# Main expert rounds regrouped into cycles of three, with one extra expert block per cycle transposed on VectorE instead of TensorE

A Trainium2 kernel in raw Bass, reviewed for correctness before it was run.

## The reference

~~~python
import math
import jax, jax.numpy as jnp
from jax import lax
import numpy as np
D_MODEL = 1024
BATCH = 1
SEQ = 256
DEPTH = 1
GRID_W = 64
WIN_H = 8
WIN_W = 16
NA_HEADS = 8
NA_HEAD_DIM = 64
NA_WIDTH = NA_HEADS * NA_HEAD_DIM
SG_GROUPS = 4
SG_GROUP_DIM = 128
SG_WIDTH = SG_GROUPS * SG_GROUP_DIM
SG_CHUNK = 128
IN_COLS = 3 * NA_WIDTH + 2 * SG_WIDTH + 2 * D_MODEL
PEER_HEADS = 8
PEER_N_KEYS = 128
PEER_N_EXPERTS = PEER_N_KEYS * PEER_N_KEYS
PEER_KEY_DIM = 256
PEER_HALF = PEER_KEY_DIM // 2
PEER_TOPK = 16
PEER_BLOCK = 128
DN_ALPHA = (2 * DEPTH) ** 0.25
DN_BETA = (8 * DEPTH) ** -0.25
LN_EPS = 1e-5
kernel_name = "hybrid_natten_sgu_peer_deepnorm"
def layer_norm(x, g, b):
    xf = x.astype(jnp.float32)
    mu = jnp.mean(xf, axis=-1, keepdims=True)
    xc = xf - mu
    var = jnp.mean(xc * xc, axis=-1, keepdims=True)
    y = xc * lax.rsqrt(var + LN_EPS)
    return (y * g.astype(jnp.float32) + b.astype(jnp.float32)).astype(x.dtype)
def neighbourhood_attention(q, k, v, rpb):
    b, s, h, dh = q.shape
    rows = s // GRID_W
    kh = min(WIN_H, rows)
    kw = WIN_W
    qg = q.reshape(b, rows, GRID_W, h, dh)
    kg = k.reshape(b, rows, GRID_W, h, dh)
    vg = v.reshape(b, rows, GRID_W, h, dh)
    cols = np.arange(GRID_W)
    col_start = np.clip(cols - kw // 2, 0, GRID_W - kw)
    col_idx = col_start[:, None] + np.arange(kw)[None, :]
    dc = col_idx - cols[:, None] + (WIN_W - 1)
    scale = dh ** -0.5
    def row_block(r):
        rs = jnp.clip(r - kh // 2, 0, rows - kh)
        q_r = lax.dynamic_index_in_dim(qg, r, axis=1, keepdims=False)
        k_r = lax.dynamic_slice_in_dim(kg, rs, kh, axis=1)[:, :, col_idx]
        v_r = lax.dynamic_slice_in_dim(vg, rs, kh, axis=1)[:, :, col_idx]
        dr = rs + jnp.arange(kh) - r + (WIN_H - 1)
        bias = rpb[:, dr[None, :, None], dc[:, None, :]]
        logits = jnp.einsum('bqhd,bkqwhd->bhqkw', q_r, k_r).astype(jnp.float32) * scale
        logits = logits + bias.astype(jnp.float32)[None]
        p = jax.nn.softmax(logits.reshape(b, h, GRID_W, kh * kw), axis=-1)
        p = p.reshape(b, h, GRID_W, kh, kw).astype(v.dtype)
        return jnp.einsum('bhqkw,bkqwhd->bqhd', p, v_r)
    out = lax.map(row_block, jnp.arange(rows))
    return out.transpose(1, 0, 2, 3, 4).reshape(b, s, h * dh)
def spatial_gating(u, v, norm_g, norm_b, w_s, b_s):
    b, s, _ = u.shape
    n = s // SG_CHUNK
    v = layer_norm(v, norm_g, norm_b)
    vc = v.reshape(b, n, SG_CHUNK, SG_GROUPS, SG_GROUP_DIM)
    mixed = jnp.einsum('gpq,bnqgc->bnpgc', w_s, vc) + b_s.T[None, None, :, :, None]
    return u * mixed.reshape(b, s, SG_WIDTH)
def peer_layer(x, wq, subkeys1, subkeys2, u_tab, v_tab):
    b, s, d = x.shape
    xb = x.reshape(b * s // PEER_BLOCK, PEER_BLOCK, d)
    def block(xt):
        q = (xt @ wq).reshape(PEER_BLOCK, PEER_HEADS, PEER_KEY_DIM)
        s1 = jnp.einsum('thd,nd->thn', q[..., :PEER_HALF], subkeys1).astype(jnp.float32)
        s2 = jnp.einsum('thd,nd->thn', q[..., PEER_HALF:], subkeys2).astype(jnp.float32)
        v1, i1 = lax.top_k(s1, PEER_TOPK)
        v2, i2 = lax.top_k(s2, PEER_TOPK)
        cand = (v1[..., :, None] + v2[..., None, :]).reshape(PEER_BLOCK, PEER_HEADS, PEER_TOPK * PEER_TOPK)
        vals, pos = lax.top_k(cand, PEER_TOPK)
        e1 = jnp.take_along_axis(i1, pos // PEER_TOPK, axis=-1)
        e2 = jnp.take_along_axis(i2, pos % PEER_TOPK, axis=-1)
        ids = e1 * PEER_N_KEYS + e2
        g = jax.nn.softmax(vals, axis=-1)
        a = jnp.einsum('td,thkd->thk', xt, u_tab[ids])
        hid = (jax.nn.gelu(a.astype(jnp.float32)) * g).astype(xt.dtype)
        return jnp.einsum('thk,thkd->td', hid, v_tab[ids])
    return lax.map(block, xb).reshape(b, s, d)
def setup_inputs(seed: int = 0) -> dict:
    key = jax.random.key(seed)
    ks = jax.random.split(key, 20)
    f32 = jnp.float32
    nrm = lambda k, shp, sc: jax.random.normal(k, shp, f32) * sc
    L = DEPTH
    return {
        "x": nrm(ks[0], (BATCH, SEQ, D_MODEL), 1.0),
        "w_in": nrm(ks[1], (L, D_MODEL, IN_COLS), D_MODEL ** -0.5),
        "na_rpb": nrm(ks[2], (L, NA_HEADS, 2 * WIN_H - 1, 2 * WIN_W - 1), 0.1),
        "sg_norm_g": 1.0 + nrm(ks[3], (L, SG_WIDTH), 0.02),
        "sg_norm_b": nrm(ks[4], (L, SG_WIDTH), 0.02),
        "sg_spatial_w": nrm(ks[5], (L, SG_GROUPS, SG_CHUNK, SG_CHUNK), SG_CHUNK ** -0.5),
        "sg_spatial_b": 1.0 + nrm(ks[6], (L, SG_GROUPS, SG_CHUNK), 0.02),
        "w_branch_na": nrm(ks[7], (L, NA_WIDTH, D_MODEL), NA_WIDTH ** -0.5),
        "w_branch_sg": nrm(ks[8], (L, SG_WIDTH, D_MODEL), SG_WIDTH ** -0.5),
        "w_out": nrm(ks[9], (L, D_MODEL, D_MODEL), DN_BETA * D_MODEL ** -0.5),
        "ln1_g": 1.0 + nrm(ks[10], (L, D_MODEL), 0.02),
        "ln1_b": nrm(ks[11], (L, D_MODEL), 0.02),
        "peer_wq": nrm(ks[12], (L, D_MODEL, PEER_HEADS * PEER_KEY_DIM), D_MODEL ** -0.5),
        "peer_subkeys1": nrm(ks[13], (L, PEER_N_KEYS, PEER_HALF), PEER_HALF ** -0.5),
        "peer_subkeys2": nrm(ks[14], (L, PEER_N_KEYS, PEER_HALF), PEER_HALF ** -0.5),
        "peer_u": nrm(ks[15], (L, PEER_N_EXPERTS, D_MODEL), D_MODEL ** -0.5),
        "peer_v": nrm(ks[16], (L, PEER_N_EXPERTS, D_MODEL), DN_BETA),
        "ln2_g": 1.0 + nrm(ks[17], (L, D_MODEL), 0.02),
        "ln2_b": nrm(ks[18], (L, D_MODEL), 0.02),
    }
def reference(x, w_in, na_rpb, sg_norm_g, sg_norm_b, sg_spatial_w, sg_spatial_b,
              w_branch_na, w_branch_sg, w_out, ln1_g, ln1_b, peer_wq, peer_subkeys1,
              peer_subkeys2, peer_u, peer_v, ln2_g, ln2_b):
    b, s, _ = x.shape
    splits = np.cumsum([NA_WIDTH, NA_WIDTH, NA_WIDTH, SG_WIDTH, SG_WIDTH, D_MODEL]).tolist()
    for l in range(DEPTH):
        proj = x @ w_in[l]
        q, k, v, su, sv, ga, gb = jnp.split(proj, splits, axis=-1)
        hd = (b, s, NA_HEADS, NA_HEAD_DIM)
        y_na = neighbourhood_attention(q.reshape(hd), k.reshape(hd), v.reshape(hd), na_rpb[l])
        y_sg = spatial_gating(jax.nn.gelu(su), jax.nn.gelu(sv), sg_norm_g[l], sg_norm_b[l],
                              sg_spatial_w[l], sg_spatial_b[l])
        merged = jax.nn.sigmoid(ga) * (y_na @ w_branch_na[l]) + jax.nn.sigmoid(gb) * (y_sg @ w_branch_sg[l])
        x = layer_norm(DN_ALPHA * x + merged @ w_out[l], ln1_g[l], ln1_b[l])
        y_peer = peer_layer(x, peer_wq[l], peer_subkeys1[l], peer_subkeys2[l], peer_u[l], peer_v[l])
        x = layer_norm(DN_ALPHA * x + y_peer, ln2_g[l], ln2_b[l])
    return x
_drawn_inputs = setup_inputs
def setup_inputs(seed=0):
    import zlib
    import numpy as np
    out = dict(_drawn_inputs(seed))
    spreads = {}
    factors = {'na_rpb': 2.869,
     'sg_norm_g': 3.716,
     'sg_norm_b': 3.712,
     'sg_spatial_b': 3.512,
     'ln2_g': 2.87,
     'ln2_b': 2.903}
    for name, (base, spread) in spreads.items():
        noise = np.random.default_rng([zlib.crc32(name.encode()), seed]).standard_normal(out[name].shape)
        drawn = base * np.exp(spread * noise) if base else spread * noise
        out[name] = __import__('jax').numpy.asarray(drawn.astype(out[name].dtype))
    for name, factor in factors.items():
        out[name] = (out[name] * factor).astype(out[name].dtype)
    return out
~~~

## The kernel before

This version passed the check below.

Parts that the change does not touch are left out, as marked.

~~~python
import math
import concourse.bass as bass
from concourse import mybir
F32 = mybir.dt.float32
F32R = mybir.dt.float32r
U32 = mybir.dt.uint32
ALU = mybir.AluOpType
ACT = mybir.ActivationFunctionType
AX_X = mybir.AxisListType.X
P = 128
D = 1024
T = 256
TB = T // P
KD = D // P
HEADS, DH = 8, 64
GRID_W, ROWS = 64, T // 64
WIN_H, WIN_W = 8, 16
RPB_W = 2 * WIN_W - 1
RPB_H = 2 * WIN_H - 1
W5 = 512
KW = W5 // P
GROUPS = 4
PH = 8
NK = 128
TOPK = 16
HALF = TOPK // 2
PAIRS = TOPK + (TOPK - 1) * HALF
SLOTS = PH * TOPK
ALPHA = 2.0 ** 0.25
EPS = 1e-5
LOWEST = -3.0e38
MASKED = -1.0e30
NB = NK
NPRE = 44
GROUP = 4
ROUNDS = (NB - NPRE) // GROUP
BODY = 4
AHEAD = 2
FILLS = 24
FILL_BLOCK = NB - FILLS
ZEROS = 512
STARTING = 15
NORMING = 30
ZERO_DMAS = 16
ZERO_AT = {c: 2 if c in (7, 9, 11, 13) else 1 for c in range(4, 16)}
CHUNKS = ["q", "k", "v", "sv", "su", "ga0", "ga1", "gb0", "gb1", "sg", "na", "o0", "o1", "w0", "w1", "w2", "w3"]
COL0 = {"q": 0, "k": W5, "v": 2 * W5, "su": 3 * W5, "sv": 4 * W5,
        "ga0": 5 * W5, "ga1": 6 * W5, "gb0": 7 * W5, "gb1": 8 * W5}
NHC = 2 * len(CHUNKS)
JOBS = []
for _c, _n in enumerate(CHUNKS):
    if _n in ("na", "sg"):
        JOBS += [(_n + "0", [2 * _c]), (_n + "1", [2 * _c + 1])]
    else:
        JOBS.append((_n, [2 * _c, 2 * _c + 1]))
JOB = {n: j for j, (n, _) in enumerate(JOBS)}
JOB_OF_HC = {h: j for j, (_, hs) in enumerate(JOBS) for h in hs}
LAST_HC = {j: hs[-1] for j, (_, hs) in enumerate(JOBS)}
HC = {n: 2 * c for c, n in enumerate(CHUNKS)}
BIAS_HEADS = ((0, 2), (2, 5), (5, HEADS))
BIAS_RUN = (ROWS - 1) * RPB_W + GRID_W
ATT0 = HC["v"] + 2
MIX0 = HC["sv"] + 5
YSGT0 = MIX0 + 3
OUT_PARTS = [(0, 0, D), (1, 0, D // 2), (1, D // 2, D // 2)]
PICKS_AT = {HC["w1"]: [0, 1], HC["w1"] + 1: [2], HC["w2"] + 1: [3, 4], HC["w3"]: [5]}
ROUTE_AT = {HC["w2"]: 0, HC["w3"] + 1: 1}
PICKED = 6
BATCHES = ((0, 1, 0, 1), (1, 2, 0, 1), (0, 2, 1, 2), (0, 2, 2, 4), (0, 2, 4, 6), (0, 2, 6, 8))
EARLY = len(ROUTE_AT)
ORDER = [(0, 0, 0, 16), (1, 0, 0, 16), (0, 1, 0, 16), (1, 1, 0, 16), (0, 2, 0, 16), (1, 2, 0, 8), (0, 3, 0, 16),
         (1, 2, 8, 16), (0, 4, 0, 16), (1, 3, 0, 16), (0, 5, 0, 16), (1, 4, 0, 16), (0, 6, 0, 16), (1, 5, 0, 16),
         (0, 7, 0, 16), (1, 6, 0, 16), (1, 7, 0, 16)]
MOST_HEADS = 2
PICK_COST = (1.5, 1.5, 2.3)
# ... lines 76 to 79 left out
def pick_costs(n):
    return sum(PICK_COST[m % 3] for m in range(PICKED, n))
def batch_costs(n):
    return pick_costs(6 * BATCHES[n - 1][3]) + sum(route_cost(b[3] - b[2]) for b in BATCHES[EARLY:n])
ALL_COST = batch_costs(len(BATCHES))
def splits_by(cost):
    return int((NPRE - 2) * cost / ALL_COST + 1e-6)
EXP_AFTER = [min(NPRE, 3 + splits_by(batch_costs(n) + pick_costs(6 * BATCHES[n][3]) - pick_costs(6 * BATCHES[n - 1][3])))
             for n in range(EARLY, len(BATCHES))]
Q = 32
NQ = P // Q
def free(ap, *dims, start=0):
    return bass.AP(ap.tensor, ap.offset + start, [list(ap.ap[0]), *[list(d) for d in dims]])
def hybrid_block(nc, x, w_in, na_rpb, sg_norm_g, sg_norm_b, sg_spatial_w, sg_spatial_b, w_branch_na,
# ... lines 94 to 150 left out
    H = sb("H", [P, NK * T], 25 * K1)
    u_raw = sb("u_raw", [P, 4, D], 153 * K1)
    uT_hi = sb("uT_hi", [P, 4, KD, P], 169 * K1, F32R)
    uT_lo = sb("uT_lo", [P, 4, KD, P], 185 * K1, F32R)
    uT_raw = sb("uT_raw", [P, 4, KD, P], 185 * K1)
# ... lines 156 to 182 left out
    ps = nc.psum_tensor("ps", [P, 8, 512], F32).__enter__()
    weights = nc.dram_tensor("expert_weights", (NB * P, T), F32)
    table = weights.ap()
    table_cells = table.rearrange("e t -> (e t)").unsqueeze(1)
    def block_of(n):
        return NB - NPRE // 2 + n if n < NPRE // 2 else n - NPRE // 2
    def acc(j):
        return ps[:, 2 * (j % 2):2 * (j % 2) + 2, :].rearrange("p a b -> p (a b)")
    names = ["x_in0", "x_in1", "rpb_in0", "rpb_in1", "rpb_in2", "ws_in", "bs_in", "sgn_in", "ln1_in", "sk_in", "ln2_in",
# ... lines 192 to 198 left out
             "g_fill_in0", "g_fill_in1", "g_fill_in2", "g_fill_in3", "fill_hid", "fill_done",
             "u_in0", "u_in1", "u_in2", "u_in3", "v_in0", "v_in1", "v_in2", "v_in3", "u_read", "u_turned", "uT_hi_done", "uT_lo_done", "v_hi_done",
             "v_lo_done", "a_done", "act_done", "hid_done", "hid_m", "hid_h", "y_first", "y_half", "y_done", "out_ready",
             "stored", "dve"]
    s = {n: nc.semaphore(n).__enter__() for n in names}
# ... lines 204 to 233 left out
    def _(sp):
# ... lines 235 to 241 left out
        for c, n in enumerate(CHUNKS):
# ... lines 243 to 257 left out
            if c == 2:
                sp.dma_start(bsT, sg_spatial_b[0].rearrange("g p -> p g"),
                             allow_slow_non_contiguous=True).then_inc(s["bs_in"], 16)
                sp.dma_start(sgn_g[:], sg_norm_g[0:1, :].broadcast_to([P, W5])).then_inc(s["sgn_in"], 16)
                sp.dma_start(sgn_b[:], sg_norm_b[0:1, :].broadcast_to([P, W5])).then_inc(s["sgn_in"], 16)
            for n in range(ZERO_AT.get(c, 0)):
                zero_part(sum(ZERO_AT.get(before, 0) for before in range(c)) + n)
            if c == 5:
                sp.dma_start(ln1g[:], ln1_g[0:1, :].broadcast_to([P, D])).then_inc(s["ln1_in"], 16)
                sp.dma_start(ln1b[:], ln1_b[0:1, :].broadcast_to([P, D])).then_inc(s["ln1_in"], 16)
                sp.dma_start(ln1gT, ln1_g[0].rearrange("(p k) -> p k", k=KD)).then_inc(s["ln1T_in"], 16)
                sp.dma_start(ln1bT, ln1_b[0].rearrange("(p k) -> p k", k=KD)).then_inc(s["ln1T_in"], 16)
        def load_u(b, slot):
            sp.dma_start(u_raw[:, slot, :], u_dram[bass.ds(b * P, P), :]).then_inc(s[f"u_in{slot}"], 16)
        def load_u_squares(b, slot):
            rows = u_dram[bass.ds(b * P, P), :].rearrange("(c i) (a m) -> a i c m", c=NQ, a=NQ)
            for a in range(NQ):
                sp.dma_start(u_raw[a * Q:(a + 1) * Q, slot, :].rearrange("p (c m) -> p c m", c=NQ), rows[a]) \
                    .then_inc(s[f"u_in{slot}"], 16)
        def load_v(b, slot):
            sp.dma_start(v_raw[:, slot, :], v_dram[bass.ds(b * P, P), :]).then_inc(s[f"v_in{slot}"], 16)
        def load_g_second(b, slot):
            sp.dma_start(g_in[:, slot, P:T], table[bass.ds(b * P, P), P:T]).then_inc(s[f"g_in{slot}"], 16)
        def load_fill(f):
            b, place = FILL_BLOCK + (f - GROUP) % FILLS, f % GROUP
            sp.dma_start(g_fill[:, place, :], table[b * P:(b + 1) * P, 0:P]).then_inc(s[f"g_fill_in{place}"], 16)
            load_v(b, place)
        def load_g(b, slot):
            sp.dma_start(g_in[:, slot, :], table[bass.ds(b * P, P), :]).then_inc(s[f"g_in{slot}"], 16)
        sp.wait_ge(s["mrg_lo_done"], 2)
        for n in range(2):
            load_u(block_of(n), n)
        for n in range(2, NPRE):
            sp.wait_ge(s["u_read"], n - 1)
            load_u(block_of(n), n % 2)
        sp.wait_ge(s["u_read"], NPRE - 1)
        load_u(block_of(NPRE), 0)
        sp.wait_ge(s["u_read"], NPRE)
        for k in range(1, GROUP):
            load_u_squares(block_of(NPRE + k), k)
        with sp.Fori(0, ROUNDS - 1) as i:
            sp.wait_ge(s["u_read"], i + (NPRE + 1))
            load_u(GROUP * i + block_of(NPRE + GROUP), 0)
            for k in range(1, GROUP):
                sp.wait_ge(s["u_turned"], (GROUP - 1) * i + k)
                load_u_squares(GROUP * i + block_of(NPRE + GROUP + k), k)
        sp.wait_ge(s["scattered0"], 16 * SLOTS)
        sp.wait_ge(s["u_read"], NPRE + ROUNDS)
        load_fill(0)
        for k in range(1, GROUP):
            sp.wait_ge(s["u_turned"], (GROUP - 1) * (ROUNDS - 1) + k)
            load_fill(k)
        for f in range(GROUP, FILLS):
            sp.wait_ge(s["fill_done"], f - GROUP + 1)
            load_fill(f)
        for k in range(BODY):
            sp.wait_ge(s["fill_done"], FILLS - GROUP + k + 1)
            load_v(k if k < 3 else FILL_BLOCK, k)
            if k == 1:
                sp.wait_ge(s["scattered1"], 16 * SLOTS)
                for b in range(BODY - 1):
                    load_g(b, b)
                load_g_second(FILL_BLOCK, BODY - 1)
        for m in range(AHEAD):
            sp.wait_ge(s["v_lo_done"], 2 * (m + 1))
            load_v(m + 3, m)
        def next_inputs(i, g_blocks, v_blocks, ahead=BODY):
            for k in range(BODY):
                sp.wait_ge(s["hid_done"], BODY * i + (k + 1))
                (load_g_second if k == 3 and g_blocks is mixed else load_g)(g_blocks(i, k + BODY), k)
                if k >= ahead:
                    continue
                sp.wait_ge(s["v_lo_done"], 2 * BODY * i + 2 * (k + 1 + AHEAD))
                load_v(v_blocks(i, k + 4 + AHEAD), (k + AHEAD) % BODY)
        def mixed(i, k):
            return i + k // BODY + FILL_BLOCK if k % BODY == 3 else 3 * i + (k - k // BODY)
        def whole(i, k):
            return BODY * i + (k - FILLS)
        with sp.Fori(0, FILLS - 2) as i:
            next_inputs(i, mixed, mixed)
        next_inputs(FILLS - 2, mixed, lambda i, k: mixed(i, k) if k < 2 * BODY else whole(i, k))
        with sp.Fori(FILLS - 1, NB // BODY - 2) as i:
            next_inputs(i, whole, whole)
        next_inputs(NB // BODY - 2, whole, whole, BODY - AHEAD)
        sp.dma_start(ln2g[:], ln2_g[0:1, :].broadcast_to([P, D])).then_inc(s["ln2_in"], 16)
        sp.dma_start(ln2b[:], ln2_b[0:1, :].broadcast_to([P, D])).then_inc(s["ln2_in"], 16)
        for n, (b, c, w) in enumerate(OUT_PARTS):
            sp.wait_ge(s["out_ready"], n + 1)
# ... lines 346 to 348 left out
    def _(pool):
# ... lines 350 to 354 left out
        pool.iota(iota[:], [[1, P]], base=0, channel_multiplier=0,
                  allow_small_or_imprecise_dtypes=True).then_inc(s["ident_ready"], 1)
        pool.wait_ge(s["ident_ready"], 2)
        pool.memset(eps, EPS).then_inc(s["ident_ready"], 1)
        pool.wait_ge(s["ident_ready"], 3)
        pool.iota(column, [[P, TB]], base=0, channel_multiplier=1,
                  allow_small_or_imprecise_dtypes=True).then_inc(s["zero_set"], 1)
        pool.wait_ge(s["zero_set"], 1)
        pool.memset(zeros[:], 0.0).then_inc(s["zero_set"], 1)
# ... lines 364 to 410 left out
    def _(act):
# ... lines 412 to 424 left out
        def evacuate(j):
# ... lines 426 to 428 left out
            if name in ("q", "k", "v"):
                dst = {"q": qT, "k": kT, "v": v_sb}[name]
                free_acc(act.activation(dst[:].rearrange("p a b -> p (a b)"), a, ACT.Copy), j)
            elif name[0] == "g":
                i = j - JOB["ga0"]
                dst = gates[:, 4 * i:4 * i + 4, :].rearrange("p a b -> p (a b)")
                free_acc(act.activation(dst, a, ACT.Tanh, scale=0.5), j)
            elif name in ("sv", "su"):
                dst = sv_sb if name == "sv" else su_sb
                free_acc(act.activation(dst[:].rearrange("p a b -> p (a b)"), a, ACT.Gelu_apprx_tanh), j)
            elif name in ("w0", "w1", "w2", "w3"):
                i = int(name[1])
                if i >= 2:
# ... lines 442 to 472 left out
        def copy_scores(h0, h1):
            act.wait_ge(s["key_scores"], h1)
            act.activation(sc[:, h0:h1].rearrange("p a b c d -> p (a b c d)"),
                           ps[:, 4 + h0 % 2:5 + (h1 - 1) % 2, :].rearrange("p a b -> p (a b)"),
                           ACT.Copy).then_inc(s["sc_copied"], 1)
        def round_uT(read, banks, dst):
            act.wait_ge(s["u_read"], read + 1)
            act.activation(dst.rearrange("p a b -> p (a b)"), ps[:, banks:banks + 2, :].rearrange("p a b -> p (a b)"),
                           ACT.Copy).then_inc(s["uT_hi_done"], 1)
# ... lines 482 to 486 left out
        for hc in range(NHC + 2):
# ... lines 488 to 506 left out
            for j in range(len(JOBS)):
                if LAST_HC[j] == hc - 1 and not JOBS[j][0].startswith(("na", "sg", "o")):
                    evacuate(j)
            if hc == 3:
# ... lines 511 to 528 left out
                               scale=0.5).then_inc(s["mrg_hi_done"], 1)
            if hc == NHC - 1:
                act.wait_ge(s["x1_ready"], TB)
                for n in range(2):
                    round_uT(n, 6 - 4 * n, uT_hi[:, n])
            if hc == HC["w0"]:
                sqrt_var(1, TB)
                act.wait_ge(s["shift_ready"], 1)
                act.activation(xres[:, 1, :], xres[:, 1, :], ACT.Identity, bias=shift, scale=rstd[:, 1:2]) \
                    .then_inc(s["second_normed"], 1)
                act.wait_ge(s["ln1T_in"], 32)
                for k in range(KD):
                    act.wait_ge(s["tp_done"], 6 + k // 2 + 1)
                    act.activation(x1T[:, k, :], ps[:, 4 + k // 2, k % 2 * T:(k % 2 + 1) * T], ACT.Identity,
                                   bias=ln1bT[:, k:k + 1], scale=ln1gT[:, k:k + 1]).then_inc(s["x1T_done"], 1)
            if HC["w0"] + 3 <= hc and (hc - HC["w0"] - 3) % 2 == 0 and (hc - HC["w0"] - 3) // 2 < 4:
                i = (hc - HC["w0"] - 3) // 2
                copy_scores(2 * i + (i == 0), 2 * i + 2)
            if ROUTE_AT.get(hc) == 1:
                route_exp(1)
        def gelu(n, bank, b):
            act.wait_ge(s["a_done"], n + 1)
            act.activation(H[:, bass.ds(b * T, T)], ps[:, bank, 0:T], ACT.Gelu_apprx_tanh) \
                .then_inc(s["act_done"], 1)
        def round_turned(turned, slot):
            act.wait_ge(s["u_turned"], turned)
            act.activation(uT_hi[:, slot].rearrange("p a b -> p (a b)"),
                           uT_raw[:, slot].rearrange("p a b -> p (a b)"), ACT.Copy).then_inc(s["uT_hi_done"], 1)
        for n in range(NPRE):
            if n + 2 <= NPRE:
                round_uT(n + 2, 6 - 4 * (n % 2), uT_hi[:, (n + 2) % 4])
                for batch, after in enumerate(EXP_AFTER, EARLY):
                    if after == n + 2:
                        route_exp(batch)
            else:
                round_turned(1, 1)
            gelu(n, n % 2, block_of(n))
        def main_step(i, k, tail):
            if k < 2:
                round_turned((GROUP - 1) * i + (k + 2), k + 2)
            elif not tail:
                if k == 2:
                    round_uT(i + (NPRE + 1), 6, uT_hi[:, 0])
                else:
                    round_turned((GROUP - 1) * i + GROUP, 1)
            else:
                pass
            gelu(GROUP * i + (NPRE + k), 4 + k % 2, GROUP * i + block_of(NPRE + k))
        def round_v(m, k, landed):
            act.wait_ge(s[f"v_in{k}"], landed)
            for d in range(2):
                act.activation(v_hi[:, k, d * 512:(d + 1) * 512], v_raw[:, k, d * 512:(d + 1) * 512],
                               ACT.Copy).then_inc(s["v_hi_done"], 1)
        act.wait_ge(s["route_done"], len(BATCHES))
        with act.Fori(0, ROUNDS - 1) as i:
            for k in range(GROUP):
                main_step(i, k, False)
        for k in range(GROUP):
            main_step(ROUNDS - 1, k, True)
        for k in range(BODY):
            round_v(k, k, 16 * (FILLS // GROUP) + 16)
        with act.Fori(1, NB // BODY) as i:
            for k in range(BODY):
                act.wait_ge(s["y_done"], BODY * i + (k - 3))
                round_v(BODY * i + k, k, 16 * i + (16 * (FILLS // GROUP) + 16))
        for t in range(TB):
            act.wait_ge(s["ln_var"], 2 * TB + t + 1)
            act.activation(rstd[:, t:t + 1], mv[:, 2 * t + 1:2 * t + 2], ACT.Sqrt, bias=eps).then_inc(s["ln_std"], 1)
    @block.vector
    def _(dve):
        ch = Chain(dve, s["dve"])
        def split_act(first_tp, first_hi):
            for g in range(4):
                dve.wait_ge(s["act_hi_done"], first_hi + g + 1)
                dst = act_lo[:, 2 * g:2 * g + 2, :].rearrange("p a b -> p (a b)")
                hi = act_hi[:, 2 * g:2 * g + 2, :].rearrange("p a b -> p (a b)").bitcast(F32)
                dve.tensor_tensor(dst, ps[:, 4 + g, :], hi, ALU.subtract).then_inc(s["act_lo_done"], 1)
        def row_stats(src, t, q):
            ch.step(dve.bn_stats(stats[:, 12 * t + 6 * q:12 * t + 6 * q + 6], src[:, t, 512 * q:512 * q + 512]))
        def means_and_variances(parts):
            ch.wait()
            for t in range(TB):
                dve.bn_aggr(mv[:, 2 * t:2 * t + 2], stats[:, 12 * t:12 * t + 6 * parts]).then_inc(s["ln_var"], 1)
        def normed(n, src, g, b, dst, done, gb_in, parts):
            dve.wait_ge(gb_in, 32)
            dve.wait_ge(s["ln_var"], TB * (n + 1))
            for t in range(TB):
                ch.step(dve.scalar_tensor_tensor(dst[:, t, :], src[:, t, :], mv[:, 2 * t:2 * t + 1], g[:],
                                                 ALU.subtract, ALU.mult))
                if t == 0:
                    dve.wait_ge(s["ln_std"], n + 1)
                    ch.step(dve.reciprocal(rstd[:, 0:TB], rstd[:, 0:TB]))
                ch.wait()
                for _, c, w in [p for p in parts if p[0] == t]:
                    dve.scalar_tensor_tensor(dst[:, t, c:c + w], dst[:, t, c:c + w], rstd[:, t:t + 1], b[:, c:c + w],
                                             ALU.mult, ALU.add).then_inc(done, 1)
# ... lines 625 to 717 left out
        def pick(n):
# ... lines 719 to 722 left out
            else:
# ... lines 724 to 731 left out
                top16(cv[:, t, h, :], cpos[:, t, h, :], c, cand2[:])
        def rest_uT(n, banks, slot):
            dve.wait_ge(s["uT_hi_done"], n + 1)
            dve.tensor_tensor(uT_lo[:, slot].rearrange("p a b -> p (a b)"),
                              ps[:, banks:banks + 2, :].rearrange("p a b -> p (a b)"),
                              uT_hi[:, slot].rearrange("p a b -> p (a b)").bitcast(F32), ALU.subtract) \
                .then_inc(s["uT_lo_done"], 1)
        def pre_split(before, cost):
            for n in range(2 + splits_by(before), 2 + splits_by(before + cost)):
                rest_uT(n, 6 - 4 * (n % 2), n % 4)
            return before + cost
        def route(batch, spent):
            t0, t1, h0, h1 = BATCHES[batch]
# ... lines 745 to 804 left out
        for hc in range(NHC + 2):
# ... lines 806 to 817 left out
            for j in range(len(JOBS)):
                if LAST_HC[j] == hc - 1:
                    if JOBS[j][0].startswith(("na", "sg")):
                        merge(j)
                    elif JOBS[j][0].startswith("o"):
                        residual(j - JOB["o0"])
            h = hc - ATT0 - 1
# ... lines 825 to 848 left out
                    .then_inc(s["shift_ready"], 1)
                dve.tensor_scalar(xres[:, 0, :], xres[:, 0, :], mv[:, 0:1], rstd[:, 0:1], ALU.subtract,
                                  ALU.mult).then_inc(s["first_normed"], 1)
                for g in range(4):
                    hi = act_hi[:, 2 * g:2 * g + 2, :]
                    dve.wait_ge(s["x1T_done"], 2 * g + 2)
                    dve.tensor_copy(hi, x1T[:, 2 * g:2 * g + 2, :]).then_inc(s["act_hi_done"], 1)
                    dve.wait_ge(s["act_hi_done"], 4 + g + 1)
                    dve.tensor_tensor(act_lo[:, 2 * g:2 * g + 2, :], x1T[:, 2 * g:2 * g + 2, :], hi.bitcast(F32),
                                      ALU.subtract).then_inc(s["act_lo_done"], 1)
            if hc == NHC - 1:
                for n in range(2):
                    rest_uT(n, 6 - 4 * n, n)
            if HC["w0"] < hc <= HC["w0"] + TB:
                complete_rows(hc - HC["w0"] - 1)
            if hc in PICKS_AT:
                for n in PICKS_AT[hc]:
                    pick(n)
            if hc in ROUTE_AT:
                route(ROUTE_AT[hc], 0.0)
        spent = 0.0
        for batch in range(EARLY, len(BATCHES)):
            for n in range(6 * BATCHES[batch][2], 6 * BATCHES[batch][3]):
                pick(n)
                spent = pre_split(spent, PICK_COST[n % 3])
            spent = route(batch, spent)
        def turn(n, slot, landed):
            dve.wait_ge(s[f"u_in{slot}"], landed)
            dve.wait_ge(s["a_done"], n - 3)
            dve.transpose(uT_raw[:, slot].rearrange("p k (c i) -> p c k i", c=NQ),
                          u_raw[:, slot, :].rearrange("p (c j k) -> p c k j", c=NQ, k=KD)).then_inc(s["u_turned"], 1)
        def rest_turned(n, slot):
            dve.wait_ge(s["uT_hi_done"], n + 1)
            dve.tensor_tensor(uT_lo[:, slot].rearrange("p a b -> p (a b)"),
                              uT_raw[:, slot].rearrange("p a b -> p (a b)"),
                              uT_hi[:, slot].rearrange("p a b -> p (a b)").bitcast(F32), ALU.subtract) \
                .then_inc(s["uT_lo_done"], 1)
        with dve.Fori(0, ROUNDS) as i:
            n = GROUP * i + NPRE
            for k in range(1, GROUP):
                before = 8 * NPRE if k == 1 else 0
                turn(n + k, k, 16 * NQ * i + (before + 16 * NQ))
                if k == 1:
                    rest_uT(n, 6, 0)
                else:
                    rest_turned(n + (k - 1), k - 1)
            rest_turned(n + (GROUP - 1), GROUP - 1)
        def fill_hidden(b, place, landed):
            dve.wait_ge(s[f"g_fill_in{place}"], landed)
            dve.tensor_tensor(g_fill[:, place, :], H[:, bass.ds(b * T, P)], g_fill[:, place, :], ALU.mult) \
                .then_inc(s["fill_hid"], 1)
        for k in range(GROUP):
            fill_hidden(NB - GROUP + k, k, 16)
        dve.wait_ge(s["act_done"], NB)
        with dve.Fori(1, FILLS // GROUP) as i:
            for k in range(GROUP):
                fill_hidden(GROUP * i + (FILL_BLOCK - GROUP + k), k, 16 * i + 16)
        def rest_v(m, slot):
            for d in range(2):
                dve.wait_ge(s["v_hi_done"], 2 * m + d + 1)
                dve.tensor_tensor(v_lo[:, slot, d * 512:(d + 1) * 512], v_raw[:, slot, d * 512:(d + 1) * 512],
                                  v_hi[:, slot, d * 512:(d + 1) * 512].bitcast(F32),
                                  ALU.subtract).then_inc(s["v_lo_done"], 1)
        def hidden(m, b, place, landed, head, second):
            c = P if second else 0
            slot = place
            cells = g_in[:, place, c:T]
            dve.wait_ge(s[f"g_in{place}"], landed)
            dve.tensor_tensor(cells, H[:, bass.ds(b * T + c, T - c)], cells, ALU.mult).then_inc(s["hid_m"], 1)
            dve.wait_ge(s["hid_m"], m + 1)
            if not head:
                dve.wait_ge(s["y_done"], m - (BODY - 1))
            dve.tensor_copy(hid_hi[:, slot, c:T], cells).then_inc(s["hid_h"], 1)
            dve.wait_ge(s["hid_h"], m + 1)
            dve.tensor_tensor(hid_lo[:, slot, c:T], cells, hid_hi[:, slot, c:T].bitcast(F32),
                              ALU.subtract).then_inc(s["hid_done"], 1)
        def four(i, head, mixed, ahead=4):
            for k in range(BODY):
                b = BODY * i + (k - FILLS) if not mixed else 3 * i + k if k < 3 else i + FILL_BLOCK
                hidden(BODY * i + k, b, k, 16 * i + 16, head, mixed and k == 3)
                if k < ahead:
                    rest_v(BODY * i + (k + AHEAD), (k + AHEAD) % BODY)
        dve.wait_ge(s["act_done"], NPRE // 2 + BODY)
        for m in range(AHEAD):
            rest_v(m, m)
        dve.wait_ge(s["fill_done"], FILLS)
        four(0, True, True)
        dve.wait_ge(s["act_done"], NB)
        with dve.Fori(1, FILLS) as i:
            four(i, False, True)
        with dve.Fori(FILLS, NB // BODY - 1) as i:
            four(i, False, False)
        four(NB // BODY - 1, False, False, BODY - AHEAD)
        def second_residual(t, c, w):
            cols = xres[:, t, c:c + w]
# ... lines 944 to 977 left out
    def _(pe):
# ... lines 979 to 1007 left out
        def scores(h):
# ... lines 1009 to 1014 left out
            for b in range(TB):
                ins = pe.matmul(ps[:, 4, b * T:(b + 1) * T], qT[p0:p0 + DH, h // 2, b * P:(b + 1) * P],
                                kT[p0:p0 + DH, h // 2, :], start=True, stop=True)
            ins.then_inc(s["score_done"], 1)
        def transpose_probs(h):
# ... lines 1020 to 1037 left out
        def mix(b):
# ... lines 1039 to 1041 left out
            for g in range(GROUPS):
                ins = pe.matmul(ps[:, 7, g * P:(g + 1) * P], wsT[:, g, :], sv_sb[:, b, g * P:(g + 1) * P],
                                start=True, stop=True)
            ins.then_inc(s["mix_done"], 1)
        def transpose_ysg(b2):
# ... lines 1047 to 1055 left out
        def key_scores(h):
            i = h // 2
            j = JOB["w0"] + i
            if h == 0:
                pe.wait_ge(s["pqT_first"], 1)
                pe.wait_ge(s["act_lo_done"], 8)
            elif h % 2 == 0 or h == 1:
                pe.wait_ge(s[f"acc_free{j % 2}"], j // 2 + 1)
                if h > 1:
                    pe.wait_ge(s["sc_copied"], i + 1)
            for t in range(TB):
                for f in range(2):
                    c = (t * 2 + f) * NK
                    ins = pe.matmul(ps[:, 4 + h % 2, c:c + NK], pqT[:, i % 2, 2 * (h % 2) + f, t * P:(t + 1) * P],
                                    skT[:, f, :], start=True, stop=True)
            ins.then_inc(s["key_scores"], 1)
        def transpose_u(landed, slot, banks):
            pe.wait_ge(s[f"u_in{slot}"], landed)
            for k in range(KD):
                ins = pe.transpose(ps[:, banks + k // 4, (k % 4) * P:(k % 4 + 1) * P],
                                   columns(u_raw[:, slot, :], k), ident[:])
            ins.then_inc(s["u_read"], 1)
        for hc in range(NHC + 2):
            if hc == NHC - 1:
# ... lines 1080 to 1083 left out
            if hc < NHC:
# ... lines 1085 to 1092 left out
                if name == "o0" and first:
                    pe.wait_ge(s["mrg_lo_done"], 1)
                if name == "o0" and not first:
                    pe.wait_ge(s["mrg_lo_done"], 2)
                if name == "q":
                    pe.wait_ge(s["act_lo_done"], 1 if first else 4)
                if name == "w0" and not first:
                    pe.wait_ge(s["act_lo_done"], 8)
                if hc:
# ... lines 1102 to 1110 left out
                columns_of = range(TB if natural else 4)
                for m, ks in [(m, range(KW)) for m in columns_of] if hc not in (0, HC["w0"]) else \
                        [(m, range(k, k + KW // 2)) for k in (0, KW // 2) for m in columns_of]:
                    if hc == 0 and m == 0:
# ... lines 1115 to 1118 left out
                    for k in ks:
                        for part in range(3):
# ... lines 1121 to 1132 left out
                            ins = pe.matmul(dst, l, r, start=opens, stop=(hc == hcs[-1] and k == KW - 1 and part == 2),
                                            skip_group_check=True)
                    if name == "o1" and hc == hcs[-1] and m == 0:
                        ins.then_inc(s["o1_first"], 1)
# ... lines 1137 to 1150 left out
            if 0 <= h - 4 < HEADS:
                times_v(h - 4)
            for b in range(2):
                if hc == MIX0 + b:
                    mix(b)
                if hc == YSGT0 + 2 * b:
                    transpose_ysg(b)
            if hc == HC["o1"] + 1:
                def free_banks():
                    pe.wait_ge(s["ysgT_lo_done"], 2)
                    pe.wait_ge(s["yna_lo_done"], HEADS // 2)
                    pe.wait_ge(s["probT_copied"], HEADS)
                    keep_busy(NORMING)
                transpose_rows([(s["first_normed"], 1), (s["second_normed"], 1)], free_banks)
            if hc >= HC["w0"] + 4 and (hc - HC["w0"]) % 2 == 0:
                for h in range(hc - HC["w0"] - 2, hc - HC["w0"]):
                    key_scores(h)
        def expert_inputs(slot, bank):
            for k in range(KD):
                for part in range(3):
                    ins = pe.matmul(ps[:, bank, 0:T], (uT_hi, uT_hi, uT_lo)[part][:, slot, k, :],
                                    (act_hi, act_lo, act_hi)[part][:, k, :],
                                    start=(k == 0 and part == 0), stop=(k == KD - 1 and part == 2))
            ins.then_inc(s["a_done"], 1)
        def pre_four(i, head, last):
            for k in range(4):
                n = 4 * i + k
                pe.wait_ge(s["uT_lo_done"], n + 1)
                if not (last and k == 3):
                    transpose_u(32 * i + 16 * ((k + 2) // 2 + 1), k % 2, 6 - 4 * (k % 2))
                if not (head and k < 2):
                    pe.wait_ge(s["act_done"], n - 1)
                expert_inputs(k, k % 2)
        pre_four(0, True, False)
        with pe.Fori(1, NPRE // 4 - 1) as i:
            pre_four(i, False, False)
        pre_four(NPRE // 4 - 1, False, True)
        def main_four(i, last):
            for k in range(GROUP):
                n = GROUP * i + (NPRE + k)
                pe.wait_ge(s["uT_lo_done"], n + 1)
                pe.wait_ge(s["act_done"], n - 1)
                expert_inputs(k, 4 + k % 2)
                if k == 1 and not last:
                    transpose_u(16 * i + (8 * NPRE + 32), 0, 6)
        with pe.Fori(0, ROUNDS - 1) as i:
            main_four(i, False)
        main_four(ROUNDS - 1, True)
        def fill(i, opens=False):
            for k in range(GROUP):
                pe.wait_ge(s["fill_hid"], GROUP * i + (k + 1))
                pe.wait_ge(s[f"v_in{k}"], 16 * i + 16)
                for d in range(2):
                    ins = pe.matmul(ps[:, d, :], g_fill[:, k, :], v_raw[:, k, d * 512:(d + 1) * 512],
                                    start=opens and k == 0, stop=False, skip_group_check=True)
                ins.then_inc(s["fill_done"], 1)
        fill(0, True)
        with pe.Fori(1, FILLS // GROUP) as i:
            fill(i)
        def expert_outputs(m, k, t, opens=False, closes=False, halves=(0, 1)):
            for part in range(3):
                h = (hid_hi, hid_lo, hid_hi)[part][:, k, t * P:(t + 1) * P]
                v = (v_hi, v_hi, v_lo)[part]
                for d in halves:
                    ins = pe.matmul(ps[:, 2 * t + d, :], h, v[:, k, d * 512:(d + 1) * 512],
                                    start=(opens and part == 0), stop=(closes and part == 2),
                                    skip_group_check=True)
            return ins
        def outputs_of(m, k, second=False, opens=False):
            pe.wait_ge(s["hid_done"], m + 1)
            pe.wait_ge(s["v_lo_done"], 2 * m + 2)
            for t in range(1 if second else 0, TB):
                ins = expert_outputs(m, k, t, opens and t == 1)
            ins.then_inc(s["y_done"], 1)
        def four(i, mixed, opens=False):
            for k in range(BODY):
                outputs_of(BODY * i + k, k, mixed and k == 3, opens and k == 0)
        four(0, True, True)
        with pe.Fori(1, FILLS) as i:
            four(i, True)
        with pe.Fori(FILLS, NB // BODY - 1) as i:
            four(i, False)
        for k in range(BODY):
            m = NB - BODY + k
            pe.wait_ge(s["hid_done"], m + 1)
            pe.wait_ge(s["v_lo_done"], 2 * m + 2)
            ins = expert_outputs(m, k, 0, False, k == BODY - 1)
        ins.then_inc(s["y_first"], 1)
        for d in range(2):
            for k in range(BODY):
                ins = expert_outputs(NB - BODY + k, k, 1, False, k == BODY - 1, (d,))
                if d == 1:
                    ins.then_inc(s["y_done"], 1)
# ... lines 1244 to 1246 left out
_INS = ["x", "w_in", "na_rpb", "sg_norm_g", "sg_norm_b", "sg_spatial_w", "sg_spatial_b", "w_branch_na",
        "w_branch_sg", "w_out", "ln1_g", "ln1_b", "peer_wq", "peer_subkeys1", "peer_subkeys2", "peer_u",
        "peer_v", "ln2_g", "ln2_b"]
_OUTS = [((1, T, D), "float32")]
def kernel(**inputs):
    import numpy as _np
    import concourse.bacc as _bacc
    from concourse import mybir as _mybir
    from concourse.bass_utils import run_bass_kernel_spmd as _run
    nc = _bacc.Bacc("TRN2", target_bir_lowering=False, num_devices=1)
    arrays, args = {}, []
    for name in _INS:
# ... lines 1259 to 1263 left out
        args.append(nc.dram_tensor(f"in_{name}_dram", a.shape, _mybir.dt.from_np(a.dtype), kind="ExternalInput").ap())
    for i, (shape, dtype) in enumerate(_OUTS):
        dt = _mybir.dt.from_np(_np.dtype(dtype))
        args.append(nc.dram_tensor(f"out_{i}_dram", shape, dt, kind="ExternalOutput").ap())
# ... lines 1268 to 1272 left out
~~~

## The change

The 21 main rounds become seven cycles of three rounds. In two rounds of a cycle, the block in slot 0 is still transposed on TensorE into PSUM banks 6 and 7. In the third round it is loaded as 32×32 squares and transposed on VectorE like slots 1 to 3. This takes eight transposes per cycle off TensorE, and the load, rounding and split counts on all queues are rewritten to match.

~~~diff
--- before.py
+++ after.py
@@ -33,8 +33,12 @@
 NB = NK
 NPRE = 44
 GROUP = 4
 ROUNDS = (NB - NPRE) // GROUP
+CYCLE = 3
+CYCLES = ROUNDS // CYCLE
+TURNS = (3, 3, 4)
+TURNED = (0, 3, 7)
 BODY = 4
 AHEAD = 2
 FILLS = 24
 FILL_BLOCK = NB - FILLS
@@ -294,19 +298,28 @@
         load_u(block_of(NPRE), 0)
         sp.wait_ge(s["u_read"], NPRE)
         for k in range(1, GROUP):
             load_u_squares(block_of(NPRE + k), k)
-        with sp.Fori(0, ROUNDS - 1) as i:
-            sp.wait_ge(s["u_read"], i + (NPRE + 1))
-            load_u(GROUP * i + block_of(NPRE + GROUP), 0)
+        def next_round(j, r):
+            b = CYCLE * GROUP * j + block_of(NPRE + GROUP * (r + 1))
+            if r < 2:
+                sp.wait_ge(s["u_read"], 2 * j + (NPRE + r + 1))
+            else:
+                sp.wait_ge(s["u_turned"], sum(TURNS) * j + TURNED[2])
+            (load_u_squares if r == 1 else load_u)(b, 0)
             for k in range(1, GROUP):
-                sp.wait_ge(s["u_turned"], (GROUP - 1) * i + k)
-                load_u_squares(GROUP * i + block_of(NPRE + GROUP + k), k)
+                sp.wait_ge(s["u_turned"], sum(TURNS) * j + (TURNED[r] + k))
+                load_u_squares(b + k, k)
+        with sp.Fori(0, CYCLES - 1) as j:
+            for r in range(CYCLE):
+                next_round(j, r)
+        for r in range(CYCLE - 1):
+            next_round(CYCLES - 1, r)
         sp.wait_ge(s["scattered0"], 16 * SLOTS)
-        sp.wait_ge(s["u_read"], NPRE + ROUNDS)
+        sp.wait_ge(s["u_read"], NPRE + 2 * CYCLES)
         load_fill(0)
         for k in range(1, GROUP):
-            sp.wait_ge(s["u_turned"], (GROUP - 1) * (ROUNDS - 1) + k)
+            sp.wait_ge(s["u_turned"], sum(TURNS) * (CYCLES - 1) + TURNED[2] + k)
             load_fill(k)
         for f in range(GROUP, FILLS):
             sp.wait_ge(s["fill_done"], f - GROUP + 1)
             load_fill(f)
@@ -562,30 +575,34 @@
                         route_exp(batch)
             else:
                 round_turned(1, 1)
             gelu(n, n % 2, block_of(n))
-        def main_step(i, k, tail):
+        def main_step(j, r, k, tail):
+            turned = sum(TURNS) * j + TURNED[r]
             if k < 2:
-                round_turned((GROUP - 1) * i + (k + 2), k + 2)
+                round_turned(turned + (k + 2), k + 2)
             elif not tail:
-                if k == 2:
-                    round_uT(i + (NPRE + 1), 6, uT_hi[:, 0])
+                if k == 3:
+                    round_turned(sum(TURNS) * j + (sum(TURNS) + 1 if r == 2 else TURNED[r + 1] + 1), 1)
+                elif r == 1:
+                    round_turned(sum(TURNS) * j + TURNED[2], 0)
                 else:
-                    round_turned((GROUP - 1) * i + GROUP, 1)
-            else:
-                pass
-            gelu(GROUP * i + (NPRE + k), 4 + k % 2, GROUP * i + block_of(NPRE + k))
+                    round_uT(2 * j + (NPRE + (r + 2) // 2), 6, uT_hi[:, 0])
+            n = GROUP * r + NPRE + k
+            gelu(CYCLE * GROUP * j + n, 4 + k % 2, CYCLE * GROUP * j + block_of(n))
         def round_v(m, k, landed):
             act.wait_ge(s[f"v_in{k}"], landed)
             for d in range(2):
                 act.activation(v_hi[:, k, d * 512:(d + 1) * 512], v_raw[:, k, d * 512:(d + 1) * 512],
                                ACT.Copy).then_inc(s["v_hi_done"], 1)
         act.wait_ge(s["route_done"], len(BATCHES))
-        with act.Fori(0, ROUNDS - 1) as i:
+        with act.Fori(0, CYCLES - 1) as j:
+            for r in range(CYCLE):
+                for k in range(GROUP):
+                    main_step(j, r, k, False)
+        for r in range(CYCLE):
             for k in range(GROUP):
-                main_step(i, k, False)
-        for k in range(GROUP):
-            main_step(ROUNDS - 1, k, True)
+                main_step(CYCLES - 1, r, k, r == CYCLE - 1)
         for k in range(BODY):
             round_v(k, k, 16 * (FILLS // GROUP) + 16)
         with act.Fori(1, NB // BODY) as i:
             for k in range(BODY):
@@ -882,18 +899,21 @@
             dve.tensor_tensor(uT_lo[:, slot].rearrange("p a b -> p (a b)"),
                               uT_raw[:, slot].rearrange("p a b -> p (a b)"),
                               uT_hi[:, slot].rearrange("p a b -> p (a b)").bitcast(F32), ALU.subtract) \
                 .then_inc(s["uT_lo_done"], 1)
-        with dve.Fori(0, ROUNDS) as i:
-            n = GROUP * i + NPRE
-            for k in range(1, GROUP):
-                before = 8 * NPRE if k == 1 else 0
-                turn(n + k, k, 16 * NQ * i + (before + 16 * NQ))
-                if k == 1:
-                    rest_uT(n, 6, 0)
-                else:
-                    rest_turned(n + (k - 1), k - 1)
-            rest_turned(n + (GROUP - 1), GROUP - 1)
+        with dve.Fori(0, CYCLES) as j:
+            for r in range(CYCLE):
+                n = CYCLE * GROUP * j + (NPRE + GROUP * r)
+                for k in range(1, GROUP):
+                    before = 8 * NPRE if k == 1 else 0
+                    turn(n + k, k, 16 * NQ * CYCLE * j + (before + 16 * NQ * (r + 1)))
+                    if k == 1 and r < 2:
+                        rest_uT(n, 6, 0)
+                    else:
+                        rest_turned(n + (k - 1), k - 1)
+                if r == 1:
+                    turn(n + GROUP, 0, (2 + NQ) * 16 * j + (8 * NPRE + (2 + NQ) * 16))
+                rest_turned(n + (GROUP - 1), GROUP - 1)
         def fill_hidden(b, place, landed):
             dve.wait_ge(s[f"g_fill_in{place}"], landed)
             dve.tensor_tensor(g_fill[:, place, :], H[:, bass.ds(b * T, P)], g_fill[:, place, :], ALU.mult) \
                 .then_inc(s["fill_hid"], 1)
@@ -1184,19 +1204,22 @@
         pre_four(0, True, False)
         with pe.Fori(1, NPRE // 4 - 1) as i:
             pre_four(i, False, False)
         pre_four(NPRE // 4 - 1, False, True)
-        def main_four(i, last):
+        def main_four(j, r, last):
             for k in range(GROUP):
-                n = GROUP * i + (NPRE + k)
+                n = CYCLE * GROUP * j + (NPRE + GROUP * r + k)
                 pe.wait_ge(s["uT_lo_done"], n + 1)
                 pe.wait_ge(s["act_done"], n - 1)
                 expert_inputs(k, 4 + k % 2)
-                if k == 1 and not last:
-                    transpose_u(16 * i + (8 * NPRE + 32), 0, 6)
-        with pe.Fori(0, ROUNDS - 1) as i:
-            main_four(i, False)
-        main_four(ROUNDS - 1, True)
+                if k == 1 and r != 1 and not last:
+                    landed = 2 * 16 if r == 0 else (2 + NQ) * 16 + 16
+                    transpose_u((2 + NQ) * 16 * j + (8 * NPRE + landed), 0, 6)
+        with pe.Fori(0, CYCLES - 1) as j:
+            for r in range(CYCLE):
+                main_four(j, r, False)
+        for r in range(CYCLE):
+            main_four(CYCLES - 1, r, r == CYCLE - 1)
         def fill(i, opens=False):
             for k in range(GROUP):
                 pe.wait_ge(s["fill_hid"], GROUP * i + (k + 1))
                 pe.wait_ge(s[f"v_in{k}"], 16 * i + 16)
~~~

## The check

The check is the build for the chip, then a run in the instruction-level simulator with its race detector on. The run must end, and the outputs must be finite and agree with the reference within bounds. The ways it can end:

A. it passes
B. a data race: two accesses to the same memory (SBUF, PSUM or DRAM) that nothing orders, a PSUM bank conflict among them
C. a semaphore race: a wait that different increments can meet, or an increment or clear that is not ordered with a wait and can change what the wait sees
D. deadlock or hang: instructions wait on each other for ever, whether the build finds the cycle, the simulator stops, or the run times out
E. NaN or inf turns up in an output or on the way
F. wrong values: finite, but they differ from the reference by more than the check allows
G. a read of memory that was never written or still holds another tile's data, or an access out of bounds
H. the build refuses the kernel: no space, an operand or instruction that the hardware rules do not allow, or a check of the builder such as low-precision accumulation
I. the chip stops the program with an error

## The review, before the run

**Constants.** ROUNDS is 21 and CYCLES is 7, and 44 + 12·7 = 128. Per cycle, DVE makes 3 turns in round 0. Round 1 makes 3 plus `turn(n + GROUP, 0, ...)`, and round 2 makes 3. The total is 10, with 0, 3 and 7 turns before the rounds, so `TURNED` agrees with the code.

**`u_in0`.** The pre phase leaves 352, and each cycle adds 16 + 16 + 64 = 96.
- PE waits 352+96j+32 for block 48+12j and 352+96j+112 for block 56+12j.
- DVE waits 352+96j+96 for block 52+12j.
- All three match the loads. Slots 1 to 3 gain 64 per round, as the `turn` waits expect.

**`u_read`.** It is 45 after block 44, then rises by two per cycle.
- ACT uses read 2j+45 in round 0 and 2j+46 in round 2, which is right.
- The final total is 45 + 7 + 6 = 58.

**ACT order.** The blocks rounded run 46, 47, 48, 49, 50, 51, 52, 53 and on. `uT_hi_done` therefore still counts blocks in order for `rest_uT` and `rest_turned`. Block 52 waits turn 7, block 53 turn 8 and block 57 turn 11. All are correct.

**`uT_raw` / `uT_lo` slot 0 (same bytes).** `turn(52)` waits `a_done` ≥ 49, so block 48's matmuls are finished. ACT's overwrite of `uT_hi[:, 0]` follows that turn. Safe.

**PSUM banks 6 and 7.** PE rewrites them at k = 1 of rounds 0 and 2. The wait `uT_lo_done >= n+1` already covers the DVE split of the previous occupant, and that split follows the ACT read. Safe.

**Deadlock.** `turn(52)` sits before `rest_turned(51)` and, besides its load, needs only block 48's matmuls. Those need `rest_uT(48)` and gelu 46, both earlier. SP's slot 0 wait for turn 7 comes before its waits for turns 8 to 10. No cycle found.

**`u_raw` inside the loop.** `next_round` waits for the actual reader of slot 0: PE for r = 0 and 1, and `u_turned` ≥ 10j+7 for r = 2. Safe.

**Leaving the loop: the least trusted place.** After `next_round(6, 1)`, SP runs:

`sp.wait_ge(s["u_read"], NPRE + 2 * CYCLES)` then `load_fill(0)`.

`load_fill(0)` writes `v_raw[:, 0]`. The declaration of `v_raw` is not shown, but there is little room for it elsewhere. `H` fills 25–153 KiB, and `uT_hi` and `uT_lo` at 169–201 KiB are live to the last matmul. The 16 KiB `v_raw` must then share 153–169 KiB with `u_raw`. The old waits fit this: each `load_fill(k)` waited for the last reader of `u_raw` slot k, and for slot 0 that was PE.

Now the last occupant of slot 0 is block 124 (j = 6, round 2), loaded as squares and read by DVE as turn 60+7 = 67. `u_read` = 58 proves only that PE read block 120.

The strongest turn wait SP has passed is 60+3+3 = 66, block 123. The wait for 68 stands after `load_fill(0)`.

On DVE, `turn(123)` is followed by `rest_turned(122)` and only then by `turn(124, 0)`. Nothing orders that read before the `load_v` DMA. SP does not wait for the squares DMAs of block 124 either, so their writes are also unordered with the `load_v` write. The Trainium skill's DMA page says that the same queue does not order two DMAs; only the completion semaphore does.

The `scattered0` wait may make the load late in practice. It comes from Pool's scatters of routing results, and DVE finishes routing before the main loop, so it gives no edge from turn 67. A race detector that goes by ordering should report this. If the load did land early, block 124 would be wrong. The missing wait is `u_turned` ≥ 67.

**Numerics and shapes.** The square layout and the split are the ones slots 1 to 3 already use. No new dtype or shape appears.

Chances: A 9%, B 82%, C 2%, D 2%, E 0%, F 3%, G 1%, H 1%, I 0%.

Forecast: B.

## The result

The version failed with a data race.

~~~text
RaceCondition: Single-core race (core 0)
WRITE(v_raw_108) without proper synchronization with prior op READ(u_raw_101) which is DVE instruction #753, but this WRITE is only synchronized with DVE instructions through #751. The current op is SDMA packets on HWDGE queue of SP (qSPDynamicHW) engines 0,1,2,3,4,5,6,7,8,9,10,11,12,13,14,15 (#386 on engine 0).
Prior Instruction I-3902 : DVE StreamTranspose wait:S[a_done]>=R[DVE_tmp_3876] out=[dt.float32@uT_raw_104_set:[[4096, 128], [32, 4], [128, 8], [1, 32]]] in=[dt.float32@u_raw_101_set:[[4096, 128], [256, 4], [1, 8], [8, 32]]]  update:S[u_turned]++1
Current Instruction I-633 :  SP DMACopy out=[dt.float32@v_raw_108_set:[[4096, 128], [1, 1024]]] in=[dt.float32@in_peer_v_dram_set+16252928:[[1024, 128], [1, 1024]]] queue=qSPDynamicHW mode=Copy oob_is_err=True cce_op=AluOpType.bypass single_packet=False ant_dge_precooked=True  update:S[v_in0]+=16
~~~

## The repair

A later version passed the same check. Against the failing version:

~~~diff
--- before.py
+++ after.py
@@ -309,19 +309,19 @@
             for k in range(1, GROUP):
                 sp.wait_ge(s["u_turned"], sum(TURNS) * j + (TURNED[r] + k))
                 load_u_squares(b + k, k)
         with sp.Fori(0, CYCLES - 1) as j:
             for r in range(CYCLE):
                 next_round(j, r)
         for r in range(CYCLE - 1):
             next_round(CYCLES - 1, r)
         sp.wait_ge(s["scattered0"], 16 * SLOTS)
-        sp.wait_ge(s["u_read"], NPRE + 2 * CYCLES)
+        sp.wait_ge(s["u_turned"], sum(TURNS) * (CYCLES - 1) + TURNED[2])
         load_fill(0)
         for k in range(1, GROUP):
             sp.wait_ge(s["u_turned"], sum(TURNS) * (CYCLES - 1) + TURNED[2] + k)
             load_fill(k)
         for f in range(GROUP, FILLS):
             sp.wait_ge(s["fill_done"], f - GROUP + 1)
             load_fill(f)
         for k in range(BODY):
             sp.wait_ge(s["fill_done"], FILLS - GROUP + k + 1)
~~~

## Why

The fault is at the exit from SP's main-round loads: a buffer passed to a new writer while its last reader was covered by the wrong semaphore. Numbers below are positions in processing order; `block_of` maps them to table blocks.

**Who reads slot 0 last.** Slot 0 of `u_raw` takes one position per round. After the change, TensorE reads it for rounds 0 and 1 of a cycle and counts `u_read`. For round 2, DVE reads it and counts `u_turned`, through `turn(n + GROUP, 0, ...)`. The last load, `next_round(CYCLES - 1, 1)`, fetches position 44 + 12·6 + 8 = 124. Its reader is that DVE turn, number 10·6 + 7 = 67.

**What SP waited for.** The exit line is `sp.wait_ge(s["u_read"], NPRE + 2 * CYCLES)`, or 58. TensorE reaches 58 when it has read position 120. `next_round(6, 1)` had already waited for 2·6 + 44 + 1 + 1 = 58, so the exit wait added nothing. SP's strongest turn wait by then was 60 + 3 + 3 = 66, which is position 123. In the old code the slot's last reader was TensorE, and `NPRE + ROUNDS` = 65 was the count of that read.

**How the message arises.** On DVE the end of round 1 in the last cycle runs as follows:

1. `turn(123, 3)`, the 66th turn.
2. `rest_turned(122, 2)`.
3. `turn(124, 0)`, the 67th turn.

The tool says the write is ordered through DVE #751 and conflicts with #753, two instructions apart. That fits steps 1 and 3. The reported read has the StreamTranspose form of `turn`. Its input shows no added offset, which fits slot 0.

The current operation reads `in_peer_v` at 16252928. Taken as elements, 16252928 / 1024 = 15872 = 124·128, which is table block 124. `load_fill(0)` computes b = 104 + (0 − 4) mod 24 = 124 and place 0, so this is its `load_v`. That the destination `v_raw` shares bytes with `u_raw` is not in the declarations above, but the report treats the two as one memory.

The wait on `scattered0` does not supply the missing order: DVE finishes routing before its main loop, and the report orders the write only through DVE #751, which is before turn 67.

**The repair.** One line changes. The exit wait becomes `sp.wait_ge(s["u_turned"], sum(TURNS) * (CYCLES - 1) + TURNED[2])`, or 60 + 7 = 67. SP then issues `load_fill(0)` only after the 67th turn has completed, so the read is finished.

The same wait covers the square DMAs that filled the slot. Turn 67 itself waits for `u_in0` ≥ 352 + 96·6 + 96 = 1024, which includes their completions. Dropping the `u_read` wait loses nothing, since `next_round(6, 1)` already waited for 58.

This is a cure and not a silenced check, because it waits for the real last reader. The later version with only this line changed passed. The waits for `load_fill(1)` to `load_fill(3)`, at 68, 69 and 70, were right and stay. The new rounding order, split order, TensorE waits and DVE turn are unchanged by the repair.

**Not settled.** The runs do not show whether the DMA bytes would have landed before turn 67 finished reading, nor whether any value would have differed.

## On a chip

It can do harm on a chip: if the V rows land before the 67th turn has read slot 0, position 124 is transposed from wrong data, and if the square loads land late they can overwrite V rows instead. This rests on the code and on the Trainium skill's DMA page, which says that a shared queue does not order two DMAs and that the ordering a kernel author has is the completion semaphore; how often the timing would lose is not shown (not run).

## The review in hindsight

The forecast was right, in letter, line and missing wait. The deciding step was to leave the loop arithmetic, which held up everywhere, and ask for the last occupant of slot 0 and its reader: "`u_read` = 58 proves only that PE read block 120." It then compared the strongest turn wait already passed, 66, with the 67 needed, and closed off `scattered0` as an accidental edge.

The overlap of `v_raw` and `u_raw` was inferred from the SBUF budget and from the old waits. The tool's report bears that out.

One small flaw is the wording. The review calls positions "blocks", so "block 124" there means position 124, which `block_of` maps to table block 102. The DMA that collides with it fetches V block 124, an unrelated use of the same number. The argument is not affected, but a reader could take the two for one block.

The review also missed a shorter proof: the exit wait for 58 repeats the wait that `next_round(6, 1)` had just passed, so it could not protect anything loaded after it.

## What to carry to other kernels

When a change moves the reader of a buffer slot from one engine to another, recheck every wait that guards reuse of that slot, above all the ones after the loop, where the bytes pass to another buffer. Name the last occupant, its reader and the exact count that reader posts, and compare it with the wait. Where a semaphore just counts up, a wait for a count of it that an earlier wait on the same queue already demanded protects nothing loaded since. Two DMAs on one queue do not order their writes to the same bytes, so a pending load into the slot needs an edge as well.
